# Block-diagonal transition matrices in the single Z buffer for the RWKV state chain, with the Z hand-over moved to the end of the chain

A Trainium2 kernel in Tile, reviewed for correctness before it was run.

## The reference

~~~python
import math
import jax, jax.numpy as jnp
from jax import lax
import numpy as np
D_MODEL = 1024
BATCH = 1
SEQ = 1024
DEPTH = 2
HEAD_DIM = 64
NORM_EPS = 1e-6
A_HEADS = 8
A_WIDTH = A_HEADS * HEAD_DIM
LORA_W = 64
LORA_A = 64
LNX_EPS = 64e-5
B_GROUPS = 8
B_GROUP_DIM = 64
B_WIDTH = B_GROUPS * B_GROUP_DIM
CHUNK = 128
GMLP_LN_EPS = 1e-5
EVEN_MIX = A_WIDTH + B_WIDTH
SHIFT_W = 3 * A_WIDTH + LORA_W + LORA_A
EVEN_IN = SHIFT_W + 2 * B_WIDTH + EVEN_MIX
C_HEADS = 16
C_KV_HEADS = 2
C_GROUP = C_HEADS // C_KV_HEADS
WINDOW = 128
ODD_MIX = C_HEADS * HEAD_DIM
KV_W = C_KV_HEADS * HEAD_DIM
ODD_IN = ODD_MIX + 2 * KV_W + ODD_MIX
N_EVEN = (DEPTH + 1) // 2
N_ODD = DEPTH // 2
kernel_name = "hybrid_rwkv7_gmlp_swa_adaln"
def rmsnorm(x, g, eps=NORM_EPS):
    xf = x.astype(jnp.float32)
    r = lax.rsqrt(jnp.mean(xf * xf, axis=-1, keepdims=True) + eps)
    return (xf * r).astype(x.dtype) * g
def layernorm(x, g, b, eps):
    xf = x.astype(jnp.float32)
    mu = jnp.mean(xf, axis=-1, keepdims=True)
    var = jnp.mean(jnp.square(xf - mu), axis=-1, keepdims=True)
    return ((xf - mu) * lax.rsqrt(var + eps)).astype(x.dtype) * g + b
def token_shift(p):
    return jnp.pad(p, ((0, 0), (1, 0), (0, 0)))[:, :-1]
def alibi_slopes(n_heads):
    return jnp.asarray(2.0 ** (-8.0 * np.arange(1, n_heads + 1, dtype=np.float32) / n_heads), jnp.float32)
def rwkv7_time_mix(p, mu, w0, w_up, a0, a_up, k_k, k_a, r_k, lnx_g, lnx_b):
    bsz, t_len, _ = p.shape
    p = p + mu * (token_shift(p) - p)
    r, k, v, w_lo, a_lo = jnp.split(
        p, [A_WIDTH, 2 * A_WIDTH, 3 * A_WIDTH, 3 * A_WIDTH + LORA_W], axis=-1)
    w = -jax.nn.softplus(-(w0 + jnp.tanh(w_lo) @ w_up)) - 0.5
    decay = jnp.exp(-jnp.exp(w.astype(jnp.float32))).astype(p.dtype)
    a = jax.nn.sigmoid(a0 + a_lo @ a_up)
    def heads(t):
        return t.reshape(bsz, t_len, A_HEADS, HEAD_DIM)
    kk = heads(k * k_k).astype(jnp.float32)
    kk = (kk / jnp.maximum(jnp.sqrt(jnp.sum(kk * kk, axis=-1, keepdims=True)), 1e-12)).astype(p.dtype)
    k = k * (1 + (a - 1) * k_a)
    r, k, v, decay, a = heads(r), heads(k), heads(v), heads(decay), heads(a)
    def step(S, inp):
        r_t, w_t, k_t, v_t, kk_t, a_t = inp
        sa = jnp.einsum('bhvk,bhk->bhv', S, -kk_t)
        S = (S * w_t[:, :, None, :]
             + sa[..., None] * (kk_t * a_t)[:, :, None, :]
             + v_t[..., None] * k_t[:, :, None, :])
        y_t = jnp.einsum('bhvk,bhk->bhv', S, r_t)
        return S, y_t
    xs = tuple(jnp.moveaxis(t, 1, 0) for t in (r, decay, k, v, kk, a))
    S0 = jnp.zeros((bsz, A_HEADS, HEAD_DIM, HEAD_DIM), jnp.float32)
    _, y = lax.scan(step, S0, xs)
    y = jnp.moveaxis(y, 0, 1).astype(p.dtype)
    y = layernorm(y, lnx_g.reshape(A_HEADS, HEAD_DIM), lnx_b.reshape(A_HEADS, HEAD_DIM), LNX_EPS)
    y = y + jnp.sum(r * k * r_k, axis=-1, keepdims=True) * v
    return y.reshape(bsz, t_len, A_WIDTH)
def chunked_spatial_gate(u, v, ln_g, ln_b, w_s, b_s):
    bsz, t_len, _ = u.shape
    n_chunks = t_len // CHUNK
    v = layernorm(v.reshape(bsz, t_len, B_GROUPS, B_GROUP_DIM),
                  ln_g.reshape(B_GROUPS, B_GROUP_DIM), ln_b.reshape(B_GROUPS, B_GROUP_DIM), GMLP_LN_EPS)
    v = v.reshape(bsz, n_chunks, CHUNK, B_GROUPS, B_GROUP_DIM)
    causal = jnp.tril(jnp.ones((CHUNK, CHUNK), dtype=bool))
    w = jnp.where(causal[None], w_s, jnp.zeros_like(w_s))
    mixed = jnp.einsum('gts,bcsgd->bctgd', w, v) + b_s.T[None, None, :, :, None]
    return u * mixed.reshape(bsz, t_len, B_WIDTH)
def even_mixer(h, w_in, mu, w0, w_up, a0, a_up, k_k, k_a, r_k, lnx_g, lnx_b,
               sg_ln_g, sg_ln_b, sg_w, sg_b, w_out):
    p = h @ w_in
    p_a, u, v, z = jnp.split(p, [SHIFT_W, SHIFT_W + B_WIDTH, SHIFT_W + 2 * B_WIDTH], axis=-1)
    y_a = rwkv7_time_mix(p_a, mu, w0, w_up, a0, a_up, k_k, k_a, r_k, lnx_g, lnx_b)
    y_b = chunked_spatial_gate(u, v, sg_ln_g, sg_ln_b, sg_w, sg_b)
    y = jnp.concatenate([y_a, y_b], axis=-1) * jax.nn.silu(z)
    return y @ w_out
def swa_mixer(h, w_in, sinks, w_out):
    bsz, t_len, _ = h.shape
    nb = t_len // WINDOW
    p = h @ w_in
    q, k, v, z = jnp.split(p, [ODD_MIX, ODD_MIX + KV_W, ODD_MIX + 2 * KV_W], axis=-1)
    q = q.reshape(bsz, nb, WINDOW, C_KV_HEADS, C_GROUP, HEAD_DIM)
    def band(t):
        t = jnp.pad(t.reshape(bsz, t_len, C_KV_HEADS, HEAD_DIM), ((0, 0), (WINDOW, 0), (0, 0), (0, 0)))
        t = t.reshape(bsz, nb + 1, WINDOW, C_KV_HEADS, HEAD_DIM)
        return jnp.concatenate([t[:, :-1], t[:, 1:]], axis=2)
    k_band, v_band = band(k), band(v)
    scores = jnp.einsum('bnqhgd,bnkhd->bnhgqk', q, k_band).astype(jnp.float32) * (HEAD_DIM ** -0.5)
    qi = jnp.arange(WINDOW)[:, None]
    kj = jnp.arange(2 * WINDOW)[None, :]
    dist = qi + WINDOW - kj
    key_pos = (jnp.arange(nb)[:, None, None] - 1) * WINDOW + kj[None]
    valid = (dist >= 0)[None] & (dist < WINDOW)[None] & (key_pos >= 0)
    slopes = alibi_slopes(C_HEADS).reshape(C_KV_HEADS, C_GROUP)
    scores = scores - slopes[None, None, :, :, None, None] * dist.astype(jnp.float32)
    scores = jnp.where(valid[None, :, None, None], scores, -jnp.inf)
    sink = sinks.reshape(C_KV_HEADS, C_GROUP).astype(jnp.float32)[None, None, :, :, None, None]
    m = jnp.maximum(jnp.max(scores, axis=-1, keepdims=True), sink)
    e = jnp.exp(scores - m)
    probs = e / (jnp.sum(e, axis=-1, keepdims=True) + jnp.exp(sink - m))
    out = jnp.einsum('bnhgqk,bnkhd->bnqhgd', probs.astype(v_band.dtype), v_band)
    y = out.reshape(bsz, t_len, ODD_MIX) * jax.nn.silu(z)
    return y @ w_out
def setup_inputs(seed: int = 0) -> dict:
    key = jax.random.key(seed)
    ks = jax.random.split(key, 32)
    f32 = jnp.float32
    nrm = lambda k, shape, s: (jax.random.normal(k, shape, f32) * s).astype(f32)
    D = D_MODEL
    return {
        "x": nrm(ks[0], (BATCH, SEQ, D), 1.0),
        "c": nrm(ks[1], (BATCH, D), 1.0),
        "ada_w": nrm(ks[2], (DEPTH, D, 3 * D), 0.2 * D ** -0.5),
        "ada_b": nrm(ks[3], (DEPTH, 3 * D), 0.1),
        "norm_g": 1.0 + nrm(ks[4], (DEPTH, D), 0.02),
        "e_w_in": nrm(ks[5], (N_EVEN, D, EVEN_IN), D ** -0.5),
        "e_mu": jax.random.uniform(ks[6], (N_EVEN, SHIFT_W), f32),
        "e_w0": -0.5 + nrm(ks[7], (N_EVEN, A_WIDTH), 0.5),
        "e_w_up": nrm(ks[8], (N_EVEN, LORA_W, A_WIDTH), 0.5 * LORA_W ** -0.5),
        "e_a0": nrm(ks[9], (N_EVEN, A_WIDTH), 0.5),
        "e_a_up": nrm(ks[10], (N_EVEN, LORA_A, A_WIDTH), 0.5 * LORA_A ** -0.5),
        "e_k_k": 0.85 + nrm(ks[11], (N_EVEN, A_WIDTH), 0.05),
        "e_k_a": 1.0 + nrm(ks[12], (N_EVEN, A_WIDTH), 0.05),
        "e_r_k": nrm(ks[13], (N_EVEN, A_HEADS, HEAD_DIM), 0.1),
        "e_lnx_g": 1.0 + nrm(ks[14], (N_EVEN, A_WIDTH), 0.02),
        "e_lnx_b": nrm(ks[15], (N_EVEN, A_WIDTH), 0.02),
        "e_sg_ln_g": 1.0 + nrm(ks[16], (N_EVEN, B_WIDTH), 0.02),
        "e_sg_ln_b": nrm(ks[17], (N_EVEN, B_WIDTH), 0.02),
        "e_sg_w": nrm(ks[18], (N_EVEN, B_GROUPS, CHUNK, CHUNK), CHUNK ** -0.5),
        "e_sg_b": 1.0 + nrm(ks[19], (N_EVEN, B_GROUPS, CHUNK), 0.02),
        "e_w_out": nrm(ks[20], (N_EVEN, EVEN_MIX, D), EVEN_MIX ** -0.5),
        "o_w_in": nrm(ks[21], (N_ODD, D, ODD_IN), D ** -0.5),
        "o_sinks": nrm(ks[22], (N_ODD, C_HEADS), 0.5),
        "o_w_out": nrm(ks[23], (N_ODD, ODD_MIX, D), ODD_MIX ** -0.5),
        "final_g": 1.0 + nrm(ks[24], (D,), 0.02),
    }
def reference(x, c, ada_w, ada_b, norm_g, e_w_in, e_mu, e_w0, e_w_up, e_a0, e_a_up,
              e_k_k, e_k_a, e_r_k, e_lnx_g, e_lnx_b, e_sg_ln_g, e_sg_ln_b, e_sg_w, e_sg_b,
              e_w_out, o_w_in, o_sinks, o_w_out, final_g):
    cond = jax.nn.silu(c)
    for i in range(DEPTH):
        mod = cond @ ada_w[i] + ada_b[i]
        shift, scale, gate = jnp.split(mod[:, None, :], 3, axis=-1)
        h = rmsnorm(x, norm_g[i]) * (1 + scale) + shift
        j = i // 2
        if i % 2 == 0:
            y = even_mixer(h, e_w_in[j], e_mu[j], e_w0[j], e_w_up[j], e_a0[j], e_a_up[j],
                           e_k_k[j], e_k_a[j], e_r_k[j], e_lnx_g[j], e_lnx_b[j],
                           e_sg_ln_g[j], e_sg_ln_b[j], e_sg_w[j], e_sg_b[j], e_w_out[j])
        else:
            y = swa_mixer(h, o_w_in[j], o_sinks[j], o_w_out[j])
        x = x + gate * y
    return rmsnorm(x, final_g)
_drawn_inputs = setup_inputs
def setup_inputs(seed=0):
    import zlib
    import numpy as np
    out = dict(_drawn_inputs(seed))
    spreads = {}
    factors = {'norm_g': 8.0,
     'e_w0': 28.672,
     'e_w_up': 64.0,
     'e_a0': 3.509,
     'e_a_up': 3.916,
     'e_k_k': 64.0,
     'e_k_a': 8.0,
     'e_r_k': 3.348,
     'e_lnx_g': 64.0,
     'e_lnx_b': 181.674,
     'e_sg_ln_g': 64.0,
     'e_sg_ln_b': 64.0,
     'e_sg_b': 64.0,
     'o_sinks': 200.0,
     'final_g': 22.121,
     'e_sg_w': 3.733,
     'o_w_in': 8.0,
     'o_w_out': 8.0}
    for name, (base, spread) in spreads.items():
        noise = np.random.default_rng([zlib.crc32(name.encode()), seed]).standard_normal(out[name].shape)
        drawn = base * np.exp(spread * noise) if base else spread * noise
        out[name] = __import__('jax').numpy.asarray(drawn.astype(out[name].dtype))
    for name, factor in factors.items():
        out[name] = (out[name] * factor).astype(out[name].dtype)
    return out
~~~

## The kernel before

This version passed the check below.

Parts that the change does not touch are left out, as marked.

~~~python
import math
from contextlib import ExitStack
import numpy as np
import concourse.bacc as _bacc
import concourse.bass as bass
import concourse.tile as tile
from concourse import mybir
from concourse._compat import with_exitstack
F32 = mybir.dt.float32
F32R = mybir.dt.float32r
BF16 = mybir.dt.bfloat16
AF = mybir.ActivationFunctionType
ALU = mybir.AluOpType
AX = mybir.AxisListType
PSUM = bass.MemoryType.PSUM
DRAM = bass.MemoryType.DRAM
P = 128
D = 1024
T = 1024
KC = 8
HT = 512
NB = 8
KAPPA = 0.5 * math.exp(-0.5)
NORM_EPS = 1e-6
LNX_EPS = 64e-5
GMLP_EPS = 1e-5
BIG = 1e30
ZF = 0
COLS = {}
# ... lines 30 to 36 left out
NPAR = _n
CONSTS = {}
# ... lines 39 to 45 left out
NCON = _n
# ... lines 47 to 49 left out
LAT = {"debt": 0.7, "share": 0.4, "p1": 2.31, "uw": 3.0, "mq": 4.0, "f0": 0.5, "sv0": 4.0, "wo": 2.31, "x1": 6.0, "yf": 7.85, "fetch": 3.85, "unit_norm": 12.0, "c81": 4.0, "qt1": 1.5, "bkt": 1.0, "qt2": 20.0, "qt3": 1.65, "qt4": 1.77, "qt5": 1.2, "qt6": 1.0, "yn": 12.0, "gm_tail1": 1.0, "gm_tail2": 12.0, "lnb": 1.0, "do_ada1": 5.25, "pick1": 0.5, "hop": 1.3, "ada": 8.0}
# ... lines 51 to 79 left out
def tile_kernel(ctx, tc, x, cons, par, rows, ada, ada0, ew, wup, sgw, sgb, ewo, ow, owo, out, dbg=None):
# ... lines 81 to 85 left out
    def behind(op, other):
        tc.add_manual_dep(op.ins, other.name, mybir.DependencyInfo(mybir.DependencyClass.NoSync, mybir.DependencyReason.DATA), reason="paced")
# ... lines 88 to 102 left out
    V = nc.vector
    S = nc.scalar
    G = nc.gpsimd
    cp = ctx.enter_context(tc.tile_pool(name="cp", bufs=1))
    wp = ctx.enter_context(tc.tile_pool(name="wp", bufs=2))
    dp = ctx.enter_context(tc.tile_pool(name="dp", bufs=1, space=DRAM))
    pp = ctx.enter_context(tc.tile_pool(name="pp", bufs=2, space=PSUM))
    pes = ExitStack()
    ps = pes.enter_context(tc.tile_pool(name="ps", bufs=2, space=PSUM, reuse_waits="tile"))
    def pproj(name):
        return pp.tile([P, HT], F32, name=name, tag="proj", bufs=2)
    def pm(name):
        return ps.tile([P, HT], F32, name=name, tag="m", bufs=2)
    def pg(name):
        return ps.tile([P, HT], F32, name=name, tag="g", bufs=1)
    def psc(name):
        return ps.tile([P, HT], F32, name=name, tag="sc", bufs=1)
    def pM():
        return ps.tile([P, HT], F32, name="pM", tag="M", bufs=1)
    con = cp.tile([P, NC0], F32, name="con")
    nc.scalar.dma_start(out=con, in_=cons[:, 0:NC0])
    prm = cp.tile([P, NPAR], F32, name="prm")
# ... lines 125 to 131 left out
    nhalf = cp.tile([P, 16], F32, name="nhalf")
    G.memset(nhalf, -0.5)
    ones = cp.tile([P, 1], F32, name="ones")
    G.memset(ones, 1.0)
    der = cp.tile([P, 64], F32, name="der")
# ... lines 137 to 152 left out
    cond = cp.tile([P, 8], F32, name="cond")
    cth = cp.tile([P, 8], F32, name="cth")
# ... lines 155 to 157 left out
    scol = cp.tile([P, 16], F32, name="scol")
    bcol = cp.tile([P, 16], F32, name="bcol")
# ... lines 160 to 170 left out
    def rms_scale(xt, pool, pf):
        st = pool.tile([P, 4], F32, name="st", tag="st", bufs=4)
# ... lines 173 to 178 left out
    def h_block(layer, xn, h, c0, pool, pf, bufs, tag):
        hi, lo = h[c0 // HT]
        sl = slice(c0 % HT, c0 % HT + P)
        for g in range(2):
            gs = slice(g * 4, g * 4 + 4)
            hf = pool.tile([P, 4, P], F32, name="hf", tag=tag, bufs=bufs)
# ... lines 185 to 193 left out
    def wfetch(src):
        raws = [wp.tile([P, 4, P], F32, name="wraw", tag="wraw", bufs=3) for g in range(2)]
# ... lines 196 to 200 left out
    def wsplit(raws, pace=True, E=G):
        hi = wp.tile([P, KC, P], F32R, name="whi", tag="whi", bufs=2)
        lo = wp.tile([P, KC, P], F32R, name="wlo", tag="wlo", bufs=2)
# ... lines 204 to 212 left out
    def proj(w, h, half):
# ... lines 214 to 220 left out
        return pt
    def gproj(w, half, hs=None):
        whi, wlo = w
        hhi, hlo = (hs or h)[half]
        pt = pproj("pproj")
        for k in range(KC):
# ... lines 227 to 233 left out
    hp = ctx.enter_context(tc.tile_pool(name="hp", bufs=1, reuse_waits="tile"))
    def new_hh(half):
        return tuple(hp.tile([P, KC, HT], F32R, name=n, tag=n + str(half)) for n in ("hi", "lo"))
# ... lines 237 to 240 left out
    rt = rfs.enter_context(tc.tile_pool(name="rt", bufs=1, side="right", reuse_waits="tile"))
    BOOST = 1000000
    carry = cp.tile([P, 13], F32, name="carry")
    smask = rt.tile([P, HT], BF16, name="smask")
    G.memset(smask, 1.0)
    G.memset(smask[:, 0:HT:64], 0.0)
    wupt = rt.tile([P, 512], F32, name="wupt", tag="wupt", bufs=1)
    nc.scalar.dma_start(out=wupt, in_=wup)
    lora = rt.tile([P, T], F32, name="lora", tag="lora", bufs=1)
    oblr = rt.tile([P, P], F32R, name="oblr")
# ... lines 251 to 263 left out
    def krv_evac(n, j):
        def f(half, pt):
            t = rt.tile([P, HT], F32, name="krv", tag="krv", bufs=6)
# ... lines 267 to 269 left out
    FIRST = ((12, lora_evac), (4, krv_evac(4, 0)), (0, krv_evac(0, 0)), (8, krv_evac(8, 0)))
    les = ExitStack()
    u1 = les.enter_context(tc.tile_pool(name="u1", bufs=1, reuse_waits="tile"))
    lp = les.enter_context(tc.tile_pool(name="lp", bufs=1, reuse_waits="tile"))
    ws = [[wp.tile([P, KC, P], F32R, name="w" + n, tag="w" + n, bufs=2) for n in ("hi", "lo")] for i in range(2)]
    ws += [[u1.tile([P, KC, P], F32R, name="w", tag=t, bufs=1) for t in ts] for ts in (("SV", "AR"), ("PA", "BR"))]
    with tc.tile_pool(name="st0", bufs=1, side="right", reuse_waits="tile") as sp, tc.manual_schedule(engines={nc.tensor.engine}):
        def xnorm(b):
            xt = sp.tile([P, D], F32, name="x0", tag="x", bufs=4)
# ... lines 279 to 286 left out
        xT = sp.tile([P, KC, HT], F32, name="xT")
# ... lines 288 to 295 left out
        def wpiece(i, g):
            gs = slice(g * 4, g * 4 + 4)
            raw = rt.tile([P, 4, P], F32, name="wr", tag="krv", bufs=6)
# ... lines 299 to 301 left out
        def ada_first(q):
            acc = sp.tile([P, 4, P], F32, name="acc", tag="acc", bufs=2)
            for g in range(4):
                raw = sp.tile([P, 2, 4, P], F32, name="adaraw", tag="adaraw", bufs=4)
# ... lines 306 to 327 left out
        def hbuild(k, E):
            hf = sp.tile([P, HT], F32, name="hf", tag="hf", bufs=2)
            V.tensor_scalar(out=hf, in0=xT[:, k, :], scalar1=scol[:, k:k + 1], scalar2=bcol[:, k:k + 1], op0=ALU.mult, op1=ALU.add)
            hsplit(k, 0, hf, E)
        def hlate(k, A, E):
# ... lines 333 to 335 left out
            hf = lp.tile([P, HT], F32, name="hf", tag="tp", bufs=2)
# ... lines 337 to 341 left out
        pts = [pproj("p0"), pproj("p1"), pM(), ps.tile([P, HT], F32, name="py", tag="y", bufs=1)]
# ... lines 343 to 389 left out
    y0d = dp.tile([P, KC, T], F32, name="y0d")
    gated = dp.tile([2, D], F32, name="gated")
    gls = ExitStack()
    gl = gls.enter_context(tc.tile_pool(name="gl", bufs=1, reuse_waits="tile"))
    res = ExitStack()
    u0 = res.enter_context(tc.tile_pool(name="u0", bufs=1, side="right", reuse_waits="tile"))
    rsol = res.enter_context(tc.tile_pool(name="rsol", bufs=1, side="right", reuse_waits="tile"))
    rcon = rsol.tile([P, NC1 - NC0], F32, name="rcon")
# ... lines 398 to 400 left out
    Z = rsol.tile([P, 8, P], F32, name="Z")
    G.memset(Z, 0.0)
    Sst = lp.tile([P, 64], F32, name="Sst")
    i2 = lp.tile([P, 64], F32, name="i2")
    G.tensor_tensor(out=i2, in0=ident[:, 0:64], in1=ident[:, 64:128], op=ALU.add)
    rows2 = (slice(0, 64), slice(64, 128))
    def utile(u, shape, name):
        return (u1 if u % 2 else u0).tile(shape, F32, name=name, tag=name, bufs=1)
    def tmp(nm, tag="t", bufs=5):
        return (lp if tag == "tp" else rt).tile([P, HT], F32, name=nm, tag=tag, bufs=bufs)
    def norm_scale(pt, sq, scale, eps, op0, op1, nm, pool):
        S.activation(sq, pt, AF.Square)
        st = pool.tile([P, 8], F32, name="ns" + nm, tag="ns" + nm, bufs=2)
        V.tensor_reduce(out=st, in_=sq.rearrange("p (a b) -> p a b", b=64), axis=AX.X, op=ALU.add)
        V.tensor_scalar(out=st, in0=st, scalar1=scale, scalar2=eps, op0=op0, op1=op1)
        iv = pool.tile([P, 8], F32, name="ni" + nm, tag="ni" + nm, bufs=2)
        G.tensor_tensor(out=iv, in0=st, in1=nhalf[:, 0:8], op=ALU.pow)
        V.tensor_tensor(out=sq.rearrange("p (a b) -> p a b", b=64), in0=pt.rearrange("p (a b) -> p a b", b=64), in1=iv.unsqueeze(2).to_broadcast([P, 8, 64]), op=ALU.mult)
    def front(un):
        j, half = un // 2, un % 2
# ... lines 421 to 436 left out
        L = tmp("L")
# ... lines 438 to 458 left out
        BK = rsol.tile([P, 8, P], F32, name="BK", tag="BK", bufs=1)
# ... lines 460 to 468 left out
        qh = [rt.tile([P, HT], F32R, name="qh", tag="t", bufs=5) for n in range(2)]
        S.activation(qh[0], qb, AF.Copy)
        G.tensor_tensor(out=qh[1], in0=qb, in1=qh[0].bitcast(F32), op=ALU.subtract)
        pre[0] = un + 1
        yield lambda: scanned[0] >= un - 1
        AR = utile(un, [P, 2, 8, 64], "AR")
        e18 = c8(E1)
        V.scalar_tensor_tensor(out=AR[:, 0, :, 1:64], in0=kk8[:, :, 1:64], scalar=-1.0, in1=e18[:, :, 0:63], op0=ALU.mult, op1=ALU.mult)
        V.tensor_scalar(out=AR[:, 0, :, 0:1], in0=kk8[:, :, 0:1], scalar1=-1.0, scalar2=None, op0=ALU.mult)
        G.tensor_tensor(out=AR[:, 1, :, :], in0=c8(rS), in1=e18, op=ALU.mult)
        dC = lp.tile([P, 8], F32, name="dC", tag="dC", bufs=3)
        G.tensor_copy(dC.unsqueeze(2), e18[:, :, 63:64])
        us[un] = dict(AR=AR, BK=BK, dC=dC)
        solvable[0] = un + 1
        yield LAT["f0"]
        SV = utile(un, [P, 8, 2, 64], "SV")
# ... lines 485 to 493 left out
        BR = utile(un, [P, 8, 2, 2, 64], "BR")
# ... lines 495 to 500 left out
        PA = utile(un, [P, 8, 2, 64], "PA")
        pt = pm("an")
        for i in range(4):
            transpose(pt[:, i * P:(i + 1) * P], AR[:, 0, 2 * i:2 * i + 2, :], ident)
        p4 = pt.rearrange("p (i e k) -> p i e k", i=4, e=2)
        for e in range(2):
            for cp in range(2):
                S.activation(PA[rows2[e], cp:8:2, 1, :], p4[rows2[cp], :, e, :], AF.Copy)
        us[un].update(SV=SV, BR=BR, PA=PA)
        scannable[0] = un + 1
        pq = pm("bon")
        for n in range(2):
            mm(pq, lhsT=oblr, rhs=qh[n], start=n == 0, stop=n == 1)
        yield lambda: posted[0] >= un - 1
        bv = lp.tile([P, HT], F32, name="bv", tag="bv", bufs=2)
        V.tensor_tensor(out=bv, in0=pq, in1=vS, op=ALU.mult)
        us[un].update(bv=bv)
    def solve(un):
        AR, BK = us[un]["AR"], us[un].pop("BK")
        yield LAT["sv0"]
        yield lambda: scannable[0] > un
        SV, BR, PA = (us[un][k] for k in ("SV", "BR", "PA"))
        AV = rsol.tile([P, 8, 64], F32, name="AV", tag="AV", bufs=1)
        def qt(nm, shape=(16, 16)):
            return rsol.tile([P, *shape], F32, name=nm, tag="q", bufs=5)
        Dg = qt("Dg")
        Dgv = Dg.rearrange("p (b c) t -> p c b t", b=2)
        N21 = rsol.tile([P, 8, 32], F32, name="N21", tag="N21", bufs=1)
        mr4 = RC("mr", 64).unsqueeze(1).to_broadcast([P, 4, 64])
        ma4 = RC("ma", 64).unsqueeze(1).to_broadcast([P, 4, 64])
        for g in range(2):
            cg = slice(g * 4, g * 4 + 4)
            pts = [pm("A"), pM()]
            for i in range(4):
                c = g * 4 + i
                for hd in range(2):
                    hs = rows2[hd]
                    mm(pts[hd][:, i * P:(i + 1) * P], lhsT=BK[hs, c, :], rhs=AR[hs, :, c, :], start=True, stop=True)
            for hd in range(2):
                os = rows2[1 - hd]
                p4 = pts[hd].rearrange("p (c t) -> p c t", t=P)
                V.tensor_tensor(out=BR[:, cg, hd, 1, :], in0=p4[:, :, 64:128], in1=mr4, op=ALU.mult)
                V.tensor_tensor(out=AV[os, cg, :], in0=p4[os, :, 0:64], in1=ma4[os], op=ALU.mult)
                b0 = hd * 64
                for qd in range(2):
                    rows = slice(b0 + qd * 32, b0 + qd * 32 + 32)
                    ac = qd * 32
                    S.activation(Dgv[rows, cg, :, :], p4[rows, :, ac:ac + 32].rearrange("p c (b t) -> p c b t", b=2), AF.Copy)
                S.activation(N21[b0:b0 + 32, cg, :], p4[b0:b0 + 32, :, 32:64], AF.Copy)
            yield LAT["qt1"]
        solving[0] = un + 1
        LN = rsol.tile([P, 16, 32], F32, name="LN", tag="LN", bufs=1)
        V.transpose(LN, Dg.rearrange("p x t -> p t x").unsqueeze(2).to_broadcast([P, 16, 2, 16]))
        LT = rsol.tile([P, 16, 8], F32, name="LT", tag="LT", bufs=1)
        S.activation(LT.rearrange("p a b -> p (a b)"), RC("lt16", 128), AF.Copy)
# ... lines 556 to 561 left out
        for i in range(1, 16):
            nc_ = i // 2 + 1
            pr = rsol.tile([P, 8, 16], F32, name="pr", tag="pr", bufs=1)
            V.tensor_tensor(out=pr[:, 0:nc_, 0:i + 1], in0=Lf[:, i:i + 1, 0:i + 1].to_broadcast([P, nc_, i + 1]), in1=LTt[:, 0:nc_, 0:i + 1], op=ALU.mult)
            V.tensor_reduce(out=LT[:, i, 0:nc_], in_=pr[:, 0:nc_, 0:i + 1], axis=AX.X, op=ALU.add)
        Tm = qt("Tm")
        V.transpose(Tm.rearrange("p x (k r) -> p k r x", r=2), LTt.unsqueeze(2).to_broadcast([P, 8, 2, 16]))
        ZT = qt("ZT", (8, 32))
        V.tensor_tensor(out=ZT.rearrange("p c (b t) -> p b c t", b=2), in0=Tm.rearrange("p (b c) t -> p b c t", b=2),
                        in1=RC("bm", 2).unsqueeze(2).unsqueeze(3).to_broadcast([P, 2, 8, 16]), op=ALU.mult)
        Zq = qt("Zq", (8, 32))
        V.transpose(Zq, ZT)
        Df = Dg.rearrange("p x t -> p (x t)")
        yield LAT["p1"]
        pt = pm("p1")
        for c in range(8):
            for e in range(2):
                mm(pt[rows2[e], c * 64:c * 64 + 64], lhsT=AV[rows2[1 - e], c, :], rhs=SV[rows2[1 - e], c, e, :], start=True, stop=True, tile_position=(64 - e * 64, e * 64))
        S.activation(PA[:, :, 0, :], pt.rearrange("p (c v) -> p c v", c=8), AF.Copy)
        yield LAT["qt2"]
        p1 = pM()
        p2 = p1[:, 256:384].rearrange("p (c t) -> p c t", t=16)
        for c in range(8):
            for qd in range(4):
                a = qd * 32
                mm(p1[a:a + 32, c * 32:c * 32 + 32], lhsT=Df[a:a + 16, 112 + c * 16:144 + c * 16], rhs=ZT[a:a + 16, c, :], start=True, stop=True, tile_position=(a, a))
        M0 = qt("M0", (8, 32))
        S.activation(M0, p1[:, 0:256].rearrange("p (c t) -> p c t", t=32), AF.Copy)
        yield LAT["qt3"]
        for c in range(8):
            for qd in range(4):
                a = qd * 32
                mm(p2[a:a + 32, c, :], lhsT=M0[a:a + 32, c, :], rhs=Zq[a:a + 32, c, 16:32], start=True, stop=True, tile_position=(a, a))
        V.tensor_tensor(out=Zq[:, :, 16:32], in0=Zq[:, :, 16:32], in1=p2, op=ALU.add)
        Tq = qt("Tq", (8, 32))
        V.transpose(Tq, Zq)
        yield lambda: wdone[0] >= un
        for qd in range(4):
            rs = slice(qd * 32, qd * 32 + 32)
            zc = qd * 32
            if qd % 2:
                V.tensor_copy(Z[rs, :, zc:zc + 32], Zq[rs])
            else:
                S.activation(Z[rs, :, zc:zc + 32], Zq[rs], AF.Copy)
        yield LAT["qt4"]
        p1 = pM()
        p1v = p1.rearrange("p (c t) -> p c t", t=64)
        for c in range(8):
            for hd in range(2):
                a, b = hd * 64, hd * 64 + 32
                mm(p1v[b:b + 32, c, 0:32], lhsT=N21[a:a + 32, c, :], rhs=Tq[a:a + 32, c, :], start=True, stop=True, tile_position=(a, b))
        M1 = qt("M1", (8, 32))
        S.activation(M1[32:64], p1v[32:64, :, 0:32], AF.Copy)
        S.activation(M1[96:128], p1v[96:128, :, 0:32], AF.Copy)
        yield LAT["qt5"]
        for c in range(8):
            for hd in range(2):
                a, b = hd * 64, hd * 64 + 32
                mm(p1v[a:a + 32, c, 32:64], lhsT=M1[b:b + 32, c, :], rhs=Zq[b:b + 32, c, :], start=True, stop=True, tile_position=(b, a))
        S.activation(Z[0:32, :, 32:64], p1v[0:32, :, 32:64], AF.Copy)
        S.activation(Z[64:96, :, 96:128], p1v[64:96, :, 32:64], AF.Copy)
        yield LAT["qt6"]
    def prep(un):
        u = us[un]
        AR, SV, BR, PA, dC = (u[k] for k in ("AR", "SV", "BR", "PA", "dC"))
        for g in range(2):
            cg = slice(g * 4, g * 4 + 4)
            pt = pm("uw")
            for i in range(4):
                mm(pt[:, i * P:(i + 1) * P], lhsT=Z[:, g * 4 + i, :], rhs=PA[:, g * 4 + i, :, :], start=True, stop=True)
            p4 = pt.rearrange("p (c a v) -> p c a v", c=4, a=2)
            S.activation(PA[:, cg, 1, :], p4[:, :, 1, :], AF.Copy)
            S.activation(SV[0:64, cg, 0, :], p4[0:64, :, 0, :], AF.Copy)
            S.activation(SV[64:128, cg, 1, :], p4[64:128, :, 0, :], AF.Copy)
        wdone[0] = un + 1
        yield LAT["uw"]
        for g in range(2):
            cg = slice(g * 4, g * 4 + 4)
            pt = pm("mq")
            for i in range(4):
                for e, hs in enumerate(rows2):
                    mm(pt[hs, i * P:(i + 1) * P], lhsT=PA[hs, g * 4 + i, 1, :], rhs=BR[hs, g * 4 + i, e, :, :], start=True, stop=True)
            p4 = pt.rearrange("p (c a v) -> p c a v", c=4, a=2)
            V.tensor_tensor(out=AR[:, 0, cg, :], in0=p4[:, :, 0, :], in1=i2.unsqueeze(1).to_broadcast([P, 4, 64]), op=ALU.add)
            V.tensor_tensor(out=AR[:, 1, cg, :], in0=p4[:, :, 1, :], in1=AR[:, 1, cg, :], op=ALU.add)
        pn = pm("pn")
        for c in range(8):
            for e, hs in enumerate(rows2):
                mm(pn[hs, c * 64:c * 64 + 64], lhsT=BR[:, c, e, 0, :], rhs=SV[:, c, e, :], start=True, stop=True)
        V.tensor_tensor(out=PA[:, :, 0, :], in0=pn.rearrange("p (c v) -> p c v", c=8), in1=dC.unsqueeze(2).to_broadcast([P, 8, 64]), op=ALU.mult)
        yield LAT["mq"]
    def scan(un):
        half, u = un % 2, us[un]
        AR, SV, BR, PA, dC = (u[k] for k in ("AR", "SV", "BR", "PA", "dC"))
        if half:
            V.tensor_copy(PA[:, 0, 1, :], Sst)
        else:
            V.tensor_copy(PA[:, 1, 1, :], PA[:, 0, 0, :])
        yield LAT["hop"]
        pc = psc("chain")
        for c in range(1 - half, 8 - half):
            yc = slice(c * 64, c * 64 + 64)
            for hs in rows2:
                mm(pc[hs, yc], lhsT=AR[hs, 0, c, :], rhs=PA[hs, c, 1, :], start=True, stop=True)
            V.scalar_tensor_tensor(out=PA[:, c + 1, 1, :] if c < 7 else Sst, in0=pc[:, yc], scalar=dC[:, c:c + 1], in1=PA[:, c, 0, :], op0=ALU.mult, op1=ALU.add)
            if c == 4:
                py = ps.tile([P, HT], F32, name="py", tag="y", bufs=1)
                for i in range(8):
                    for e, hs in enumerate(rows2):
                        mm(py[hs, i * 64:i * 64 + 64], lhsT=BR[:, i, e, 1, :], rhs=SV[:, i, e, :], start=i == 0, stop=False)
            if c < 7:
                yield LAT["hop"]
        for c in range(1 - half, 8):
            for hs in rows2:
                mm(py[hs, c * 64:c * 64 + 64], lhsT=AR[hs, 1, c, :], rhs=PA[hs, c, 1, :], start=False, stop=c == 7)
        return py
    def post(un, py):
        j, bv = un // 2, us[un]["bv"]
        sq = tmp("sqy", "tp", 2)
        norm_scale(py, sq, 1.0 / 64, LNX_EPS, ALU.mult, ALU.add, "y", lp)
        yield LAT["yn"]
        pb = pm("yt")
        for b in range(4):
            transpose(pb[:, b * P:(b + 1) * P], sq[:, b * P:(b + 1) * P], ident)
        yc = tmp("yc", "tp", 2)
        y4 = yc.rearrange("p (b c t) -> p b c t", b=4, c=2)
        p4 = pb.rearrange("p (b e t) -> p b e t", b=4, e=2)
        for e in range(2):
            for cp in range(2):
                S.activation(y4[rows2[e], :, cp, :], p4[rows2[cp], :, e, :], AF.Copy)
        V.scalar_tensor_tensor(out=bv, in0=yc, scalar=lgh[:, j:j + 1], in1=bv, op0=ALU.mult, op1=ALU.add)
    def silu2(pt, th):
        S.activation(th, pt, AF.Tanh, scale=0.5)
        V.scalar_tensor_tensor(out=th, in0=th, scalar=1.0, in1=pt, op0=ALU.add, op1=ALU.mult)
    tri = gl.tile([P, P], F32, name="tri")
    nc.scalar.dma_start(out=tri, in_=cons[:, NC1:NC2])
    def ghalf(nm, tag, bufs):
        return gl.tile([P, HT], F32, name=nm, tag=tag, bufs=bufs)
    def gm_consts(j):
        sgwt = gl.tile([P, 2, P], F32, name="sgwt", tag="sgwt", bufs=1)
        nc.scalar.dma_start(out=sgwt, in_=sgw[:, 2 * j:2 * j + 2, :])
        lnb = gl.tile([P, P], F32, name="lnb", tag="lnb", bufs=1)
        nc.scalar.dma_start(out=lnb, in_=rows[3, j * P:(j + 1) * P].partition_broadcast(P))
        bst = gl.tile([P, P], F32, name="bst", tag="bst", bufs=1)
# ... lines 706 to 708 left out
    def gm_tail(j, half, vT):
        sgwt, lnb, bst = gmc[j]
        yield LAT["gm_tail1"]
        if half == 0:
            paced(G.tensor_tensor(out=sgwt, in0=sgwt, in1=tri.unsqueeze(1).to_broadcast([P, 2, P]), op=ALU.mult))
        vn = gl.tile([P, 4, 2, 64], F32, name="vn", tag="vn", bufs=1)
        pv = pg("gvn")
# ... lines 716 to 719 left out
        st = gl.tile([P, 8], F32, name="gst", tag="gst", bufs=2)
        V.tensor_reduce(out=st, in_=sq.rearrange("p (a d) -> p a d", d=64), axis=AX.X, op=ALU.add)
        V.tensor_scalar(out=st, in0=st, scalar1=1.0 / 64, scalar2=GMLP_EPS, op0=ALU.mult, op1=ALU.add)
        rs = gl.tile([P, 8], F32, name="grs", tag="grs", bufs=2)
        G.tensor_tensor(out=rs, in0=st, in1=nhalf[:, 0:8], op=ALU.pow)
        vg = vn.rearrange("p b g d -> p (b g) d")
        V.tensor_tensor(out=vg, in0=pv.rearrange("p (a d) -> p a d", d=64), in1=rs.unsqueeze(2).to_broadcast([P, 8, 64]), op=ALU.mult)
        yield LAT["gm_tail2"]
        yield lambda: (j, half) in gated_u
        if half == 0:
            pb = pg("lnb")
# ... lines 731 to 739 left out
        mx = ghalf("mx", "gt", 3)
        V.scalar_tensor_tensor(out=mx.rearrange("p (b t) -> p b t", t=P), in0=px.rearrange("p (b t) -> p b t", t=P), scalar=PC("sg", j), in1=bst.unsqueeze(1).to_broadcast([P, 4, P]), op0=ALU.mult, op1=ALU.add)
        V.tensor_tensor(out=ut, in0=mx, in1=ut, op=ALU.mult)
        nc.sync.dma_start(out=y0d[:, 4 + j, half * HT:(half + 1) * HT], in_=ut)
    def do_ada(layer, part):
        for n in range(2):
            acc = ghalf("adacc", "gt", 3)
            c0 = part * D + n * HT
            for k in range(KC):
                raw = gl.tile([P, HT], F32, name="araw", tag="araw", bufs=1)
                nc.sync.dma_start(out=raw, in_=ada[layer, k * P:(k + 1) * P, c0:c0 + HT])
                yield LAT["do_ada1"]
                if k:
                    op = V.scalar_tensor_tensor(out=acc, in0=raw, scalar=cond[:, k:k + 1], in1=acc, op0=ALU.mult, op1=ALU.add)
                else:
                    op = V.tensor_scalar(out=acc, in0=raw, scalar1=cond[:, 0:1], scalar2=None, op0=ALU.mult)
                paced(op)
            yield LAT["ada"]
            if part < 2:
                ada_cols(layer, acc, part, n * 4, 4, pg)
            else:
                pt = pg("adag")
                mm(pt[0:1, :], lhsT=ones[:, 0:1], rhs=acc, start=True, stop=True)
                S.activation(acc[0:1, :], pt[0:1, :], AF.Copy)
                nc.sync.dma_start(out=gated[layer:layer + 1, n * HT:(n + 1) * HT], in_=acc[0:1, :])
    us, gzs, uts, gated_u, gmc = {}, {}, {}, {}, {}
    solving, solved, fronts, posted, tails, scanned = [0], [0], [0], [0], [0], [0]
    solvable, pre, scannable, wdone, prepped = [0], [0], [0], [0], [0]
    def z_evac(j):
        def f(half, pt):
            gz = lp.tile([P, HT], F32, name="gz", tag="gz", bufs=2)
            silu2(pt, gz)
            gzs[2 * j + half] = gz
        return f
    def u_evac(j):
        def f(half, pt):
            uts[j, half] = ghalf("uT", "uT", 2)
            S.activation(uts[j, half], pt, AF.Copy, scale=0.5)
        return f
    def zg_evac(j):
        def f(half, pt):
            gz = ghalf("ggz", "gt", 3)
            silu2(pt, gz)
            ut = uts.pop((j, half))
            G.tensor_tensor(out=ut, in0=gz, in1=ut, op=ALU.mult)
            gated_u[j, half] = ut
        return f
    tailq = []
    def v_evac(j):
        def f(half, pt):
            vT = ghalf("vT", "gt", 3)
            S.activation(vT, pt, AF.Copy)
            tailq.append(gm_tail(j, half, vT))
        return f
    jobs = []
# ... lines 795 to 808 left out
    def stream():
        def pick():
            for i, job in enumerate(jobs):
                if job[2]():
                    jobs.pop(i)
# ... lines 814 to 824 left out
        while cur:
# ... lines 826 to 831 left out
            if cur[2] < 12:
                yield lambda: (solvable, pre, fronts)[cur[2] // 4][0] >= 2 * (cur[2] % 4)
            cur[0](1, pt)
            while jobs and nxt is None:
# ... lines 836 to 854 left out
    def fronts_thread():
        for un in range(8):
            yield lambda: len(ks.get(un, ())) == 3 and solving[0] >= un
            yield from prioritised(front(un), BOOST)
            fronts[0] = un + 1
    def solve_thread():
        for un in range(8):
            yield lambda: solvable[0] > un
            yield from prioritised(solve(un), BOOST)
            solved[0] = un + 1
# ... lines 865 to 868 left out
    def post_gen(un, py):
        yield from prioritised(post(un, py), BOOST)
        yield lambda: un in gzs
        j, half = un // 2, un % 2
        gz = gzs.pop(un)
# ... lines 874 to 876 left out
    def prep_thread():
        for un in range(8):
            yield lambda: solved[0] > un
            yield from prioritised(prep(un), BOOST)
            prepped[0] = un + 1
    def scan_thread():
        for un in range(8):
            yield lambda: prepped[0] > un
            yield from prioritised(scan_gen(un), 2 * BOOST)
    def tail_thread():
        while tails[0] < 8:
            yield lambda: bool(tailq)
            yield from tailq.pop(0)
            tails[0] += 1
    def ada_thread():
        yield lambda: fronts[0] >= 1
        for layer, part in ((1, 0), (1, 1), (0, 2), (1, 2)):
            yield from do_ada(layer, part)
        done["ada"] = True
    x1d = dp.tile([T, D], F32, name="x1d")
    done = {}
    stored = [0]
    def wo0_thread():
        wo = done["wo0"] = []
        pool = None
        def alloc(i):
            if i < 6:
                return [rt.tile([P, HT], F32R, name="wo", tag="krv" if i < 3 else "t", bufs=6 if i < 3 else 5) for n in range(2)] if i < 5 else \
                    [rt.tile([P, HT], F32R, name="wo", tag=t, bufs=b) for t, b in (("t", 5), ("wupt", 1))]
            if i == 6:
                t = rt.tile([P, 2, HT], F32R, name="wo", tag="lora")
                return [t[:, 0, :], t[:, 1, :]]
            return [pool.tile([P, HT], F32R, name="wo", tag="wo", bufs=18) for n in range(2)]
        yield lambda: fronts[0] == 8
        for i in range(16):
            if i == 7:
                yield lambda: wdone[0] == 8 and scanned[0] >= 7
                res.close()
                pool = wes.enter_context(tc.tile_pool(name="woB", bufs=1, side="right", reuse_waits="tile"))
            raw = wp.tile([P, HT], F32, name="woraw", tag="wraw", bufs=3)
# ... lines 917 to 933 left out
    def out0_thread():
        yield lambda: "h1" in done and "wo" in done and "ada" in done and posted[0] >= 7 and tails[0] >= 7
        gate = []
        for n in range(2):
            ns = slice(n * HT, (n + 1) * HT)
            g, b = gl.tile([P, HT], F32, name="gate", tag="uT", bufs=2), gl.tile([P, HT], F32, name="gateb", tag="gt", bufs=3)
# ... lines 940 to 944 left out
        def fetch(b):
            raws = [wp.tile([P, 4, P], F32, name="wraw", tag="wraw", bufs=3) for g in range(2)]
# ... lines 947 to 951 left out
        for b in range(NB):
            if nxt is None:
                yield lambda: posted[0] == 8 and tails[0] == 8
                nxt = fetch(b)
                yield LAT["yf"]
            yh, yl = wsplit(nxt, True, V)
            nxt = None
            if b + 1 < NB and (b + 1 < 4 or posted[0] == 8 and tails[0] == 8):
                nxt = fetch(b + 1)
            yield lambda: stored[0] >= b - 1
            xt = [lp.tile([P, HT], F32, name="xr", tag=t, bufs=2) for t in ("bv", "gz")]
            for n in range(2):
                nc.scalar.dma_start(out=xt[n], in_=x[b * P:(b + 1) * P, n * HT:(n + 1) * HT])
            for n in range(2):
                ns = slice(n * HT, (n + 1) * HT)
                pt = pproj("op")
                for k in range(KC):
                    for m, (u, w) in enumerate(((yh, 0), (yh, 1), (yl, 0))):
                        mm(pt, lhsT=u[:, k, :], rhs=wo[2 * k + n][w], start=(k == 0 and m == 0), stop=(k == KC - 1 and m == 2))
                        yield 0.0
# ... lines 972 to 977 left out
        raws = wfetch(ow[9])
        yield lambda: stored[0] >= 4
        done["k0"] = yield from gproj(done["w8"], 0, done["h1"])
        done["w9"] = wsplit(raws)
# ... lines 982 to 985 left out
    def drive():
        clock[0] = debt = 0.0
        while threads:
            threads.sort(key=lambda t: t[0])
            live = []
            for t in threads:
# ... lines 992 to 999 left out
            if go is None:
                go = min(live, key=lambda t: t[2])
                debt = max(0.0, debt - (go[2] - clock[0]))
                clock[0] = go[2]
# ... lines 1004 to 1024 left out
    ps = ctx.enter_context(tc.tile_pool(name="ps1", bufs=2, space=PSUM, reuse_waits="tile"))
    def p1(tag):
        return ps.tile([P, HT], F32, name="p" + tag, tag=tag, bufs=2)
    ypl = ctx.enter_context(tc.tile_pool(name="ypl", bufs=1, side="right", reuse_waits="tile"))
    y = ypl.tile([P, KC, T], F32, name="y1")
    at = ctx.enter_context(tc.tile_pool(name="at", bufs=1, side="right", reuse_waits="tile"))
    nsink = at.tile([P, 16], F32, name="nsink")
    nc.scalar.dma_start(out=nsink, in_=rows[4, 0:16].partition_broadcast(P))
    V.tensor_scalar(out=nsink, in0=nsink, scalar1=-1.0, scalar2=None, op0=ALU.mult)
    alibi = at.tile([P, 2 * P], F32, name="alibi")
    nc.scalar.dma_start(out=alibi, in_=cons[:, NC2:NCON])
    KH = [at.tile([P, T], F32R, name=f"KH{g}") for g in range(2)]
    KL = [at.tile([P, T], F32R, name=f"KL{g}") for g in range(2)]
# ... lines 1038 to 1047 left out
    VV = at.tile([P, NB, 2, 2, 64], F32R, name="VV")
    for half in range(2):
        vt = at.tile([P, HT], F32, name="vt", tag="zth", bufs=2)
# ... lines 1051 to 1060 left out
    def attend(n, half, Q, bias):
        g = n // 4
        for i2 in range(2):
            po = ps.tile([P, 2, 2, P], F32, name="po", tag="O", bufs=2)
            for i1 in range(2):
                i = i2 * 2 + i1
                b = half * 4 + i
                k0 = 0 if b == 0 else (b - 1) * P
# ... lines 1069 to 1071 left out
                Sx = at.tile([P, 2, 2 * P + 2], F32, name="Sx", tag="Sx", bufs=5)
                nm = at.tile([P, 2], F32, name="nm", tag="nm", bufs=4)
                sm = at.tile([P, 2], F32, name="sm", tag="sm", bufs=4)
                G.tensor_copy(Sx[:, :, 2 * P:2 * P + 1], nsink[:, 2 * n:2 * n + 2].unsqueeze(2))
                for e in range(2):
                    mm(pS3[:, e, 0:nk], lhsT=Q[e][:, i * P:(i + 1) * P], rhs=KH[g][:, k0:k0 + nk], start=True, stop=False)
# ... lines 1078 to 1085 left out
                rc = at.tile([P, 2], F32, name="rc", tag="rc", bufs=4)
# ... lines 1087 to 1095 left out
                PH = at.tile([P, 2, 2 * P], F32R, name="PH", tag="PH", bufs=2)
                PL = at.tile([P, 2, 2 * P], F32R, name="PL", tag="PL", bufs=2)
# ... lines 1098 to 1103 left out
                for pp_ in (PH, PL):
                    for kb in range(2 - nkb, 2):
                        mm(pov, lhsT=VV[:, b - 1 + kb, g, :, :], rhs=pp_[:, kb, :], start=first, stop=(kb == 1 and pp_ is PL))
                        first = False
            ysl = slice(half * HT + i2 * 2 * P, half * HT + (i2 + 1) * 2 * P)
            cm = at.tile([P, 2, P], F32, name="cm", tag="cm", bufs=2)
            S.activation(cm[0:64], po[64:128, :, 0, :], AF.Copy)
# ... lines 1111 to 1115 left out
    def zgate(n, w, half):
        sl = slice(half * HT, (half + 1) * HT)
        pt = proj(w, h, half)
        th = at.tile([P, HT], F32, name="zth", tag="zth", bufs=2)
        S.activation(th, pt, AF.Tanh, scale=0.5)
        V.scalar_tensor_tensor(out=y[:, n, sl], in0=th, scalar=1.0, in1=pt, op0=ALU.add, op1=ALU.mult)
    def qproj(n, w, half):
        pt = proj(w, h, half)
        Q = []
        for e in range(2):
# ... lines 1126 to 1128 left out
            q = at.tile([P, HT], F32R, name="Q", tag=tag, bufs=bufs)
# ... lines 1130 to 1143 left out
    def biases(n):
        bias = []
        for e in range(2):
            slope = 2.0 ** (-8.0 * (2 * n + e + 1) / 16)
            bt = at.tile([P, 2 * P], F32, name="bias", tag="bias", bufs=4)
# ... lines 1149 to 1161 left out
    for n in range(2):
        hi, lo = new_hh(n)
        for k in range(KC):
            raw = wp.tile([P, HT], F32, name="wraw", tag="wraw", bufs=3)
# ... lines 1166 to 1175 left out
    def half_tiles(name, tag, bufs, src, dt=F32):
        ts = [at.tile([P, HT], dt, name=name, tag=tag, bufs=bufs) for n in range(2)]
        for n in range(2):
            nc.scalar.dma_start(out=ts[n], in_=src(slice(n * HT, (n + 1) * HT)))
        return ts
    gate = half_tiles("gate", "Q", 8, lambda ns: gated[1, ns].partition_broadcast(P))
    gb = half_tiles("gateb", "zth", 2, lambda ns: rows[1, ns].partition_broadcast(P))
    for n in range(2):
        V.tensor_tensor(out=gate[n], in0=gate[n], in1=gb[n], op=ALU.add)
    fg = half_tiles("fg", "zth", 2, lambda ns: rows[2, ns].partition_broadcast(P))
    for b in range(NB):
        sl = slice(b * P, (b + 1) * P)
        yh = wp.tile([P, KC, P], F32R, name="yh", tag="whi", bufs=2)
        yl = wp.tile([P, KC, P], F32R, name="yl", tag="wlo", bufs=2)
        S.activation(yh, y[:, :, sl], AF.Copy)
        V.tensor_tensor(out=yl, in0=y[:, :, sl], in1=yh.bitcast(F32), op=ALU.subtract)
        xt = half_tiles("xr", "Q", 8, lambda ns: x1d[sl, ns])
        st = at.tile([P, 4], F32, name="st", tag="st", bufs=4)
        cuts = (0, HT, D) if b < NB - 1 else (0, HT, HT + 256, D)
        for i, (c0, c1) in enumerate(zip(cuts, cuts[1:])):
            wh, wl = (w[:, :, c0 % HT:c0 % HT + c1 - c0] for w in wo[c0 // HT])
            xs_ = xt[c0 // HT][:, c0 % HT:c0 % HT + c1 - c0]
# ... lines 1198 to 1252 left out
def kernel(**inputs):
# ... lines 1254 to 1256 left out
    args = {
        k: nc.dram_tensor(k, a.shape, mybir.dt.from_np(a.dtype), kind="ExternalInput").ap()
        for k, a in arrays.items()
    }
    args["out"] = nc.dram_tensor("out", (T, D), F32, kind="ExternalOutput").ap()
# ... lines 1262 to 1266 left out
~~~

## The change

Each hop of the state chain multiplied two 64×64 transition matrices, one per head, with two matmuls. The change writes both into the diagonal blocks of the 128×128 slices of `Z`, which is free once the U/W products are done, so that one full-array matmul makes a hop. Since `Z` now stays in use until the chain's last hop, the next unit's solve waits on a new counter `hopped` instead of `wdone`. It also clears the two lower off-diagonal 32×32 blocks that the solve relies on being zero.

~~~diff
--- before.py
+++ after.py
@@ -594,9 +594,11 @@
                 mm(p2[a:a + 32, c, :], lhsT=M0[a:a + 32, c, :], rhs=Zq[a:a + 32, c, 16:32], start=True, stop=True, tile_position=(a, a))
         V.tensor_tensor(out=Zq[:, :, 16:32], in0=Zq[:, :, 16:32], in1=p2, op=ALU.add)
         Tq = qt("Tq", (8, 32))
         V.transpose(Tq, Zq)
-        yield lambda: wdone[0] >= un
+        yield lambda: hopped[0] >= un
+        for e in range(2):
+            G.memset(Z[e * 64 + 32:e * 64 + 64, :, e * 64:e * 64 + 32], 0.0)
         for qd in range(4):
             rs = slice(qd * 32, qd * 32 + 32)
             zc = qd * 32
             if qd % 2:
@@ -641,9 +643,10 @@
             for i in range(4):
                 for e, hs in enumerate(rows2):
                     mm(pt[hs, i * P:(i + 1) * P], lhsT=PA[hs, g * 4 + i, 1, :], rhs=BR[hs, g * 4 + i, e, :, :], start=True, stop=True)
             p4 = pt.rearrange("p (c a v) -> p c a v", c=4, a=2)
-            V.tensor_tensor(out=AR[:, 0, cg, :], in0=p4[:, :, 0, :], in1=i2.unsqueeze(1).to_broadcast([P, 4, 64]), op=ALU.add)
+            for e, hs in enumerate(rows2):
+                V.tensor_tensor(out=Z[hs, cg, hs], in0=p4[hs, :, 0, :], in1=i2[hs].unsqueeze(1).to_broadcast([64, 4, 64]), op=ALU.add)
             V.tensor_tensor(out=AR[:, 1, cg, :], in0=p4[:, :, 1, :], in1=AR[:, 1, cg, :], op=ALU.add)
         pn = pm("pn")
         for c in range(8):
             for e, hs in enumerate(rows2):
@@ -660,10 +663,11 @@
         yield LAT["hop"]
         pc = psc("chain")
         for c in range(1 - half, 8 - half):
             yc = slice(c * 64, c * 64 + 64)
-            for hs in rows2:
-                mm(pc[hs, yc], lhsT=AR[hs, 0, c, :], rhs=PA[hs, c, 1, :], start=True, stop=True)
+            mm(pc[:, yc], lhsT=Z[:, c, :], rhs=PA[:, c, 1, :], start=True, stop=True)
+            if c == 7 - half:
+                hopped[0] = un + 1
             V.scalar_tensor_tensor(out=PA[:, c + 1, 1, :] if c < 7 else Sst, in0=pc[:, yc], scalar=dC[:, c:c + 1], in1=PA[:, c, 0, :], op0=ALU.mult, op1=ALU.add)
             if c == 4:
                 py = ps.tile([P, HT], F32, name="py", tag="y", bufs=1)
                 for i in range(8):
@@ -763,9 +767,9 @@
                 S.activation(acc[0:1, :], pt[0:1, :], AF.Copy)
                 nc.sync.dma_start(out=gated[layer:layer + 1, n * HT:(n + 1) * HT], in_=acc[0:1, :])
     us, gzs, uts, gated_u, gmc = {}, {}, {}, {}, {}
     solving, solved, fronts, posted, tails, scanned = [0], [0], [0], [0], [0], [0]
-    solvable, pre, scannable, wdone, prepped = [0], [0], [0], [0], [0]
+    solvable, pre, scannable, wdone, hopped, prepped = [0], [0], [0], [0], [0], [0]
     def z_evac(j):
         def f(half, pt):
             gz = lp.tile([P, HT], F32, name="gz", tag="gz", bufs=2)
             silu2(pt, gz)
~~~

## The check

The check is the build for the chip, then a run in the instruction-level simulator with its race detector on. The run must end, and the outputs must be finite and agree with the reference within bounds. The ways it can end:

A. it passes
B. a data race: two accesses to the same memory (SBUF, PSUM or DRAM) that nothing orders, a PSUM bank conflict among them
C. a semaphore race: a wait that different increments can meet, or an increment or clear that is not ordered with a wait and can change what the wait sees
D. deadlock or hang: instructions wait on each other for ever, whether the build finds the cycle, the simulator stops, or the run times out
E. NaN or inf turns up in an output or on the way
F. wrong values: finite, but they differ from the reference by more than the check allows
G. a read of memory that was never written or still holds another tile's data, or an access out of bounds
H. the build refuses the kernel: no space, an operand or instruction that the hardware rules do not allow, or a check of the builder such as low-precision accumulation
I. the chip stops the program with an error

## The review, before the run

**Algebra of the hop.** The old code formed `AR[hs, 0, c, :]`ᵀ times `PA[hs, c, 1, :]` per head. The new code stores the same matrix at `Z[hs, cg, hs]` and runs `mm(pc[:, yc], lhsT=Z[:, c, :], rhs=PA[:, c, 1, :], ...)`. The cross-head blocks `Z[0:64, :, 64:128]` and `Z[64:128, :, 0:64]` are zeroed once by `G.memset(Z, 0.0)`. No later write touches them, so the product is the same.

**Restoring Z for the next solve.** The solve writes four diagonal 32×32 blocks plus `Z[0:32, :, 32:64]` and `Z[64:96, :, 96:128]`. The blocks left dirty are `[32:64, 0:32]` and `[96:128, 64:96]`. The new memset gives exactly those for e = 0 and 1. Safe.

**Shapes and engines.** `p4[hs, :, 0, :]`, `i2[hs]` broadcast and `Z[hs, cg, hs]` are all [64, 4, 64], with matching start partitions. `i2` is two stacked identities. GpSimd touches only SBUF. Each V op has one PSUM input. Safe.

**Remaining readers of AR[:, 0].** These are the A products and the `an` transposes, both of which want the original value. The y products read `AR[:, 1]`. Safe.

**Counter `hopped`.** An even unit hops c = 1..7 and an odd one c = 0..6, so `c == 7 - half` is the last hop both times. Solve(un) waits for scan(un-1), which waits for prep(un-1), which waits for solve(un-1). There is no cycle. At that wait the solve's PSUM `M` tile has already been read. Unit 0 passes at once.

**PSUM chain bank.** One start/stop matmul per 64-column slice replaces two. V reads the slice afterwards under Tile's tracking. Safe.

**Lifetime of Z at the last unit.** This place deserves the least trust. `Z` is allocated from `rsol`, which is registered in `res`. `wo0_thread` still has `yield lambda: wdone[0] == 8 and scanned[0] >= 7`, followed by `res.close()` and the new pool `woB` on the same side. That condition was right while the U/W products were the last use of `Z`.

Now prep(7) sets `wdone[0] = 8`, yields `LAT["uw"]` = 3.0, and only then writes `Z[hs, cg, hs]`. After `LAT["mq"]` = 4.0, scan(7) reads `Z` in seven hops 1.3 apart. By the `LAT` values alone, the last hop falls at least 16 model units after `wdone` reaches 8.

`scanned[0] >= 7` already holds, because solve(7) waited for scan(6)'s last hop. By the `LAT` values, `wo0_thread` should be waiting at i = 7 before then. Solve(7) alone spends `qt2` = 20, while pieces 0..6 use front tiles and pace at roughly 2.3 each. The close therefore falls inside prep(7)'s first yield.

The memory overlaps too. `u0` holds about 20 KiB per partition (AR 4, SV 4, BR 8, PA 4), and `Z` sits near the base of `rsol`. `woB` takes 18 × 2 KiB = 36 KiB from the same region, which should cover `Z`. Unit 7's other operands are in `u1` and `lp`, and `i2` was kept in `lp`. Only `Z` is stranded.

**How it shows.** Tracing writes and reads of a tile whose pool is closed most likely makes the builder refuse. If the builder accepts them with releases fixed at the close, `wo` writes and the hop reads are unordered, or the hops read another tile's bytes. If the release follows every accessor, later ones included, the `wo` tiles merely wait. That either works or blocks in a slot cycle through `wraw`. Which of these holds cannot be closed from the visible code.

**Numerics.** Added terms are zero times finite state. Nothing changes.

Chances: A 13%, B 17%, C 1%, D 12%, E 2%, F 3%, G 16%, H 36%, I 0%.

Forecast: H

## The result

The version deadlocked.

~~~text
DeadlockException: Deadlock detected!
Tile wraw_6273 (needed by I-6275, InstDMACopy from kernel.py::197) is waiting for a slot of tag 'wraw' (without tag= or offset=, a tile's tag is its name) of pool 'wp' (bufs=3); all of that tag's slots are held by woraw_6183, woraw_6200, woraw_6251.
Tile xr_6783 (needed by I-6785, InstDMACopy from kernel.py::968) is waiting for a slot of tag 'bv' of pool 'lp' (bufs=2); all of that tag's slots are held by bv_5449, xr_6703.
Tile xr_6784 (needed by I-6786, InstDMACopy from kernel.py::968) is waiting for a slot of tag 'gz' of pool 'lp' (bufs=2); all of that tag's slots are held by gz_5945, xr_6704.
Tile araw_6455 (needed by I-6456, InstDMACopy from kernel.py::754) is waiting for a slot of tag 'araw' (without tag= or offset=, a tile's tag is its name) of pool 'gl' (bufs=1); all of that tag's slots are held by araw_6285.
If the tiles on a line above must be live at the same time, raise bufs= for their tag or give some of them another tag.
  line 1266, in kernel: with tile.TileContext(nc, schedule_with_timeline_sim=True) as tc:
~~~

## The repair

A later version passed the same check. Against the failing version:

~~~diff
--- before.py
+++ after.py
@@ -908,19 +908,19 @@
                 return [rt.tile([P, HT], F32R, name="wo", tag="krv" if i < 3 else "t", bufs=6 if i < 3 else 5) for n in range(2)] if i < 5 else \
                     [rt.tile([P, HT], F32R, name="wo", tag=t, bufs=b) for t, b in (("t", 5), ("wupt", 1))]
             if i == 6:
                 t = rt.tile([P, 2, HT], F32R, name="wo", tag="lora")
                 return [t[:, 0, :], t[:, 1, :]]
             return [pool.tile([P, HT], F32R, name="wo", tag="wo", bufs=18) for n in range(2)]
         yield lambda: fronts[0] == 8
         for i in range(16):
             if i == 7:
-                yield lambda: wdone[0] == 8 and scanned[0] >= 7
+                yield lambda: hopped[0] == 8
                 res.close()
                 pool = wes.enter_context(tc.tile_pool(name="woB", bufs=1, side="right", reuse_waits="tile"))
             raw = wp.tile([P, HT], F32, name="woraw", tag="wraw", bufs=3)
             nc.sync.dma_start(out=raw, in_=ewo[i // 2 * P:(i // 2 + 1) * P, i % 2 * HT:(i % 2 + 1) * HT])
             yield LAT["wo"]
             hi, lo = alloc(i)
             wo.append((hi, lo))
             a = S.activation(hi, raw, AF.Copy)
             b = (V if i % 2 else G).tensor_tensor(out=lo, in0=raw, in1=hi.bitcast(F32), op=ALU.subtract)
~~~

## Why

**The fault.** The change gives `Z` a longer life but leaves the guard in `wo0_thread` that hands its memory on: `yield lambda: wdone[0] == 8 and scanned[0] >= 7`, then `res.close()` and the pool `woB`. `Z` is a tile of `rsol`, which lies on the right side as `woB` does. The 18 `wo` tiles of 2 KiB take 36 KiB. `u0` holds 20 KiB, and `rcon` and then `Z` (4 KiB) come next, so `woB` should reach `Z`.

Before the change, the last access to `Z` was the U/W loop of `prep(7)`, which stands ahead of `wdone[0] = un + 1`. After it, two groups of accesses follow that line:
- the four writes to `Z[hs, cg, hs]` (two `g`, two halves) in `prep(7)`;
- seven matmuls with `lhsT=Z[:, c, :]` in `scan(7)`, for c = 0 to 6.

**Code order.** The guard can open once `wdone` is 8. The `wo` pieces traced from then until the last hop stand earlier in code than that hop. `Z` is released only after all its accessors. A `wo` tile placed on `Z` therefore waits for instructions that stand later in code.

**How the message comes about.**
- A piece's `woraw` is read by `S.activation(hi, raw, AF.Copy)` and by the subtract into `lo`. While `hi` and `lo` wait, `woraw` stays held. The tag `wraw` has three slots, and the message shows all three held by `woraw_6183`, `woraw_6200` and `woraw_6251`.
- `wraw_6273`, numbered after them, is a weight fetch in `wfetch` (`kernel.py::197`). It waits for one of the three.
- The cycle closes if a hop of unit 7 must wait for work that needs this fetch. A likely form is a projection matmul that uses the fetched weight and is kept ahead of the hop on the tensor engine.
- The other lines look like consequences. `bv_5449` and `gz_5945` still hold slots that the `xr` tiles want, which fits a unit 7 whose post step cannot run. `araw_6285` waits for an accumulate that has not run.

No line names `Z` or a `woB` tile. The tag `wo` has 18 slots for the 18 tiles of pieces 7 to 15, so it is not short of slots. That points to a wait for the memory beneath them.

**The repair.** One line changes: the guard becomes `yield lambda: hopped[0] == 8`. `scan(7)` sets that value right after tracing the seventh hop. The close, the pool and every `wo` tile in it then stand after the last access to `Z`, and their wait for its memory is on earlier work.

The dropped terms are covered. Unit 7's hops need `prepped[0] > 7`, which follows `wdone[0] = 8`. `scan_thread` finishes unit 6 before it starts unit 7, so the even unit's tiles in `u0` are done with too.

This is a cure: no slot is added and no check is relaxed. The later version passed with this line alone, so the block-diagonal hop, the memset and the four `Z` writes were not at fault.

**Not settled.** The edge from the hop back to `wraw_6273` runs through lines left out: the ordering in `drive`, the rest of `wo0_thread` and the caller of `wfetch`. Which `wo` slot lies on `Z`, and which pieces the three `woraw` tiles belong to, is not shown either.

## On a chip

The build stops, so no program reaches a chip. If instructions with these waits were emitted, the engines would wait for each other for ever; the Trainium skill's page "Debugging Trainium Hangs" gives an unsatisfiable set of waits as a usual cause of kernel hangs. That such a program would hang on a chip is an inference and was not run.

## The review in hindsight

The review named the cause: `Z` outlives the guard `wdone[0] == 8 and scanned[0] >= 7`, and `woB` is laid over it. It then chose another letter, H at 36% against 12% for D.

The step that went wrong is "Tracing writes and reads of a tile whose pool is closed most likely makes the builder refuse." No line of the code supports that. Tile makes a tile's release depend on all its accessors, so the case to follow was the one the review set out last: "If the release follows every accessor, later ones included, the `wo` tiles merely wait."

"Merely" was the second gap. A tile laid over `Z` and traced before the last hop stands earlier in code than a hop it waits for, and each stuck piece keeps a `woraw` in a tag with `bufs=3`. `wfetch` and `fetch` draw on the same tag. Three stuck pieces therefore stop every later fetch through that tag, and the unit that must release `Z` shares its engines with the work that needs those fetches. The review even wrote "blocks in a slot cycle through `wraw`" and did not pursue it.

## What to carry to other kernels

When a change gives a buffer a later last use, search for every guard that stood for its old last use, including a pool close whose memory is opened again, and not only the guard for the next trip. A new tile laid over the old one, and standing earlier in code than the old tile's last access, waits on later work. Then look at what the waiting tile's inputs hold: a staging tag with few slots, shared with other loads, can turn that wait into a deadlock.
